# A change to a kernel

A Trainium2 kernel in Tile. Each change is traced through the code before it is run; then its result is given, and at the end why.

## The inputs

From the reference program:

~~~python
D_MODEL = 2048
BATCH = 1
SEQ = 512
DEPTH = 1
D_MIX = D_MODEL
GLA_HEADS = 4
GLA_DK = 64
GLA_DV = 128
GLA_GATE_RANK = 16
GLA_GATE_NORMALIZER = 16.0
HGRN_HEADS = 4
HGRN_DK = 128
HGRN_DV = 128
MLA_HEADS = 8
MLA_Q_RANK = 512
MLA_KV_RANK = 512
MLA_NOPE = 128
MLA_ROPE = 64
MLA_DV = 128
ROPE_THETA = 10000.0
D_FF = -(-8 * D_MODEL // (3 * 256)) * 256
CHUNK = 64
Q_BLOCK = 128
EPS = 1e-6
IN_SIZES = (
    GLA_HEADS * GLA_DK,
    GLA_HEADS * GLA_DK,
    GLA_HEADS * GLA_DV,
    GLA_GATE_RANK,
    GLA_HEADS * GLA_DV,
    HGRN_HEADS * HGRN_DK,
    HGRN_HEADS * HGRN_DK,
    HGRN_HEADS * HGRN_DV,
    HGRN_HEADS * HGRN_DV,
    MLA_Q_RANK,
    MLA_KV_RANK,
    MLA_ROPE,
)
D_IN = sum(IN_SIZES)
kernel_name = "hybrid_gla_hgrn2_mla_sandwich_trunk"
_first_inputs = setup_inputs
_narrow_inputs = setup_inputs
~~~

The reference program's inputs, by name, type and shape:

~~~text
x: float32 [1, 512, 2048]
positions: int32 [1, 512]
attn_pre_norm: float32 [1, 2048]
w_in: float32 [1, 2048, 4688]
gla_gate_w2: float32 [1, 16, 256]
gla_gate_b: float32 [1, 256]
gla_out_norm: float32 [1, 128]
hgrn_lb_logits: float32 [1, 512]
hgrn_out_norm: float32 [1, 128]
mla_q_norm: float32 [1, 512]
mla_wq_b: float32 [1, 512, 1536]
mla_kv_norm: float32 [1, 512]
mla_wkv_b: float32 [1, 512, 2048]
mla_out_norm: float32 [1, 1024]
w_out: float32 [1, 2048, 2048]
attn_post_norm: float32 [1, 2048]
ffn_pre_norm: float32 [1, 2048]
w_gate: float32 [1, 2048, 5632]
w_up: float32 [1, 2048, 5632]
w_down: float32 [1, 5632, 2048]
ffn_post_norm: float32 [1, 2048]
~~~

## The kernel

This version passes the check below. Parts that the changes do not touch are left out, as marked.

~~~python
from contextlib import ExitStack, contextmanager
import numpy as np
import concourse.bass as bass
import concourse.tile as tile
from concourse import mybir
F32 = mybir.dt.float32
F32R = mybir.dt.float32r
I32 = mybir.dt.int32
U8 = mybir.dt.uint8
AF = mybir.ActivationFunctionType
ALU = mybir.AluOpType
PSUM = bass.MemoryType.PSUM
P = 128
S = 512
D = 2048
KT = D // P
DFF = 5632
FT = DFF // P
EPS = 1e-6
NTT = S // P
NU = 62
NMIX = 17
NEXT = 24
NEA = 8
NPRE = 24
NUNIT = FT
NLAST = 6
NWARM = 0
LEVELS = (64, 32, 16, 8, 4, 2, 1)
O_GQ, O_GK, O_GV, O_GLOW, O_GOUT = 0, 256, 512, 1024, 1040
O_HQ, O_HF, O_HI, O_HOUT = 1552, 2064, 2576, 3088
O_QC, O_KVC, O_KPE = 3600, 4112, 4624
C_PRE, C_POST, C_FFN = 0, 16, 32
C_MQ, C_MKV, C_MO = 48, 52, 56
C_GO, C_HO, C_LB, C_GB = 64, 65, 66, 70
C_INVF, C_SGN = 72, 73
NCC = 74
TWO_PI = 2.0 * np.pi
M23 = float(1.5 * 2 ** 23)
M34 = float(1.5 * 2 ** 34)
def _bits12(v):
    m, e = np.frexp(v)
    return float(np.ldexp(np.floor(m * 4096.0), e - 12))
# ... lines 44 to 46 left out
class Net:
    def __init__(self, tc, t, out):
        self.tc = tc
        self.nc = tc.nc
        self.t = t
        self.out = out
        self.uid = 0
    def nm(self, s):
        self.uid += 1
        return f"{s}{self.uid}"
    def u(self, dt=F32):
        return self.U.tile([P, 512], dt, tag="u", name=self.nm("u"))
    def mx(self, dt=F32):
        return self.M.tile([P, 512], dt, tag="m", name=self.nm("m"))
    def sm(self, n=4, dt=F32):
        return self.C.tile([P, 8], dt, tag="small", name=self.nm("sm"), bufs=24)[:, :n]
    def acc(self):
        return self.PA.tile([P, 512], F32, tag="acc", name=self.nm("acc"))
    def aux(self):
        return self.PX.tile([P, 512], F32, tag="aux", name=self.nm("aux"))
    def hp(self, off=40000):
        return self.tc.high_priority(off)
    def wsplit(self, src, n=1024, pool=0):
        nc = self.nc
        with self.hp():
            st = self.R.tile([P, 1024], F32, tag="ws", name=self.nm("ws"), bufs=self.nw[0])[:, :n]
            nc.sync.dma_start(st, src)
            h = self.R.tile([P, 1024], F32R, tag="wh", name=self.nm("wh"), bufs=self.nw[1])[:, :n]
            nc.scalar.activation(h, st, AF.Copy)
            lo = self.R.tile([P, 1024], F32R, tag="wl", name=self.nm("wl"), bufs=self.nw[2])[:, :n]
            d = n - pool
            nc.vector.tensor_tensor(lo[:, :d], st[:, :d], h[:, :d], op=ALU.subtract)
            if pool:
                nc.gpsimd.tensor_tensor(lo[:, d:], st[:, d:], h[:, d:], op=ALU.subtract)
        return h, lo
    def mm3(self, ps, ah, al, bh, bl, start, stop):
        mm = self.nc.tensor.matmul
        mm(ps, lhsT=ah, rhs=bh, start=start, stop=False)
        mm(ps, lhsT=ah, rhs=bl, start=False, stop=False)
        mm(ps, lhsT=al, rhs=bh, start=False, stop=stop)
    def split(self, src, hi=None, lo=None, alloc=None):
        alloc = alloc or self.u
        hi = alloc(F32R) if hi is None else hi
        lo = alloc(F32R) if lo is None else lo
        self.nc.scalar.activation(hi, src, AF.Copy)
        self.nc.vector.tensor_tensor(lo, src, hi, op=ALU.subtract)
        return hi, lo
    def gemm_fm(self, w, blk, xs, evac, ps=None):
        nk = len(xs)
        ps = ps or [self.acc(), self.acc()]
        for kc in range(nk // 4):
            wh, wl = self.wsplit(w[blk, kc])
            for k4 in range(4):
                k = kc * 4 + k4
                xh, xl = xs[k]
                for c in range(2):
                    sl = slice(k4 * 256 + c * P, k4 * 256 + (c + 1) * P)
                    self.mm3(ps[c], wh[:, sl], wl[:, sl], xh, xl, k == 0, k == nk - 1)
        with self.hp():
            for c in range(2):
                evac(c, ps[c])
    def gemm_tm(self, w, blk, xs, evac):
        nk = len(xs)
        ps = [self.acc() for _ in range(NTT)]
        for kc in range(nk // 2):
# ... lines 112 to 120 left out
        with self.hp():
            for tt in range(NTT):
                evac(tt, ps[tt])
    def rstd(self, ss, n, cols, eng=None):
        nc = self.nc
        eng = eng or nc.vector
# ... lines 127 to 144 left out
    def colsum(self, sqs, ps=None):
        ps = self.aux()[:, :NTT] if ps is None else ps
        for tt in range(NTT):
            for i, sq in enumerate(sqs):
                self.nc.tensor.matmul(ps[:, tt:tt + 1], lhsT=sq[:, tt * P:(tt + 1) * P],
                                      rhs=self.one, start=i == 0, stop=i == len(sqs) - 1)
        return ps
    def bcast(self, r):
        ps = self.aux()
        for tt in range(NTT):
            self.nc.tensor.matmul(ps[:, tt * P:(tt + 1) * P],
                                  lhsT=r[:, tt:tt + 1].broadcast_to([P, P]),
                                  rhs=self.ident, start=True, stop=True)
        return ps
    def colrms(self, sqs, n):
        return self.rstd(self.colsum(sqs), n, NTT)
    def run(self, ctx):
        tc, nc, t = self.tc, self.nc, self.t
        E = ctx.enter_context
        self.C = E(tc.tile_pool(name="cst", bufs=1))
        self.U = E(tc.tile_pool(name="uni", bufs=NU))
        self.PA = E(tc.tile_pool(name="pacc", bufs=4, space=PSUM))
        self.PX = E(tc.tile_pool(name="paux", bufs=4, space=PSUM))
        nc.scalar.preload_act_table_set("natural_log_exp_and_others")
        self.consts()
        with self.ring(3, 2, 2), tc.tile_pool(name="mix", bufs=NMIX) as self.M:
            c = lambda shape, dt, name: self.M.tile(shape, dt, name=name, bufs=1)
            self.rmask = c([P, 512], F32, "rmask")
            self.causal = c([P, 640], F32, "causal")
            self.w2 = c([P, 256], F32, "w2")
            self.rbx = c([P, 512], F32, "rbx")
            self.kph = c([P, 512], F32R, "kph")
            self.kpl = c([P, 512], F32R, "kpl")
            self.mixer()
        with self.ring(3, 3, 3), tc.tile_pool(name="ec", bufs=1, reuse_waits="tile") as self.EC:
            self.wout()
        with self.ring(3, 2, 2), tc.tile_pool(name="ext", bufs=NEXT, reuse_waits="tile") as self.M:
            self.down()
    @contextmanager
    def ring(self, *n):
        self.nw = n
        with self.tc.tile_pool(name=self.nm("ring"), bufs=1, reuse_waits="tile") as self.R:
            yield
    def consts(self):
        nc, t = self.nc, self.t
        c = lambda shape, dt, name: self.C.tile(shape, dt, name=name)
        self.col = c([P, NCC], F32, "col")
        nc.scalar.dma_start(self.col, t["cols"])
        self.ident = c([P, P], F32, "ident")
        nc.scalar.dma_start(self.ident, t["ident"])
        self.one = c([P, 1], F32, "one")
        nc.gpsimd.memset(self.one, 1.0)
        self.lmask = c([P, 7 * 64], U8, "lmask")
    def g(self, i):
        return self.col[:, i:i + 1]
    def load_xk(self, k):
        nc, t = self.nc, self.t
        with self.hp():
            st = self.mx()
            nc.sync.dma_start(st, t["xT"][k])
            xh, xl = self.u(F32R), self.u(F32R)
            nc.scalar.activation(xh, st, AF.Copy, scale=self.g(C_PRE + k))
            nc.vector.scalar_tensor_tensor(xl, st, self.g(C_PRE + k), xh,
                                           op0=ALU.mult, op1=ALU.subtract)
            self.x.append((xh, xl))
        if k == 0:
            self.xss = st
# ... lines 212 to 215 left out
    def first_blocks(self, w, evac):
# ... lines 217 to 223 left out
        ps = [[self.acc(), self.acc()] for _ in range(2)]
        for kc in range(KT // 4):
# ... lines 226 to 241 left out
        self.rx = self.C.tile([P, NTT], F32, name="rx")
# ... lines 243 to 254 left out
    def mixer(self):
        nc, t = self.nc, self.t
        wf, wt = t["wf"], t["wt"]
        def scaled(dst, fn=None, mul=None):
            def ev(c, ps):
                o = self.u()
                dst.append(o)
                if mul is None:
                    nc.vector.tensor_tensor(o, ps, self.rbx, op=ALU.mult)
                else:
                    nc.vector.scalar_tensor_tensor(o, ps, mul, self.rbx,
                                                   op0=ALU.mult, op1=ALU.mult)
                if fn is not None:
                    nc.scalar.activation(o, o, fn)
            return ev
        def tokmaj(dst, fn=AF.Copy):
            def ev(tt, ps):
                o = self.u()
                dst.append(o)
                nc.scalar.activation(o, ps, fn, scale=self.rx[:, tt:tt + 1])
            return ev
        hf, hq, hi, gk, gq, gv, qc, kvc = ([] for _ in range(8))
# ... lines 277 to 283 left out
        def hgrn(h):
            k, b = self.hgrn_prep(h, hf[h])
            yield
            yield from self.gla_group(hq[h], k, b, 1.0, [(hi, h, 0, P, 4 + h)], done)
        def gla(p):
            b = self.gla_prep(p, kpe)
            yield
            yield from self.gla_group(gq[p], gk[p], b, 1.0 / 16.0,
                                      [(gv, 2 * p, 0, 64, 2 * p),
                                       (gv, 2 * p + 1, 64, 128, 2 * p + 1)], done)
        def weave(*gens):
            gens = list(gens)
            while gens:
                for g in list(gens):
                    if next(g, 0) == 0:
                        gens.remove(g)
# ... lines 300 to 326 left out
        def finish():
            for idx, o, r in done:
                sg = gates[2 + idx // 4]
                hs = slice(idx % 4 * P, (idx % 4 + 1) * P)
                for c in range(NTT):
                    cs = slice(c * P, (c + 1) * P)
                    nc.vector.scalar_tensor_tensor(o[:, cs], o[:, cs], r[:, c:c + 1],
                                                   sg[c][:, hs], op0=ALU.mult, op1=ALU.mult)
                y[idx] = o
# ... lines 336 to 339 left out
        for kc in range(2, 4):
            for b in range(2):
                self.wout_chunk(y, b, kc, self.wps2[b])
    def prep_lb(self):
        nc = self.nc
        lg = self.col[:, C_LB:C_LB + 4]
        c = lambda n: self.C.tile([P, 4], F32, name=n)
# ... lines 347 to 357 left out
        nc.vector.tensor_scalar(self.lbn, self.lba, -1.0, None, op0=ALU.mult)
    def softlog(self, src, bias=0.0):
        nc = self.nc
        l = self.mx()
        nc.scalar.activation(l, src, AF.Abs, bias=bias)
        nc.scalar.activation(l, l, AF.Exp, scale=-1.0)
        nc.scalar.activation(l, l, AF.Ln, bias=1.0)
        return l
    def scan(self, lg):
        b = self.mx()
        self.nc.vector.tensor_tensor_scan(b, self.rmask, lg, 0.0, op0=ALU.mult, op1=ALU.add)
        return b
    def hgrn_prep(self, h, x):
        nc = self.nc
        l = self.softlog(x)
        nc.vector.scalar_tensor_tensor(x, x, 0.0, l, op0=ALU.min, op1=ALU.subtract)
        nc.vector.tensor_scalar(x, x, self.lbc[:, h:h + 1], None, op0=ALU.add)
        l2 = self.softlog(x, self.lbn[:, h:h + 1])
        nc.vector.scalar_tensor_tensor(l, x, self.lba[:, h:h + 1], l2, op0=ALU.max, op1=ALU.add)
        b = self.scan(l)
        nc.scalar.activation(x, l, AF.Exp)
        nc.vector.tensor_scalar(x, x, -1.0, 1.0, op0=ALU.mult, op1=ALU.add)
        return x, b
    def low80(self):
        nc, t = self.nc, self.t
        ps = self.acc()
        for kc in range(2):
# ... lines 385 to 393 left out
    def gla_prep(self, p, low):
        nc = self.nc
        ps = self.aux()
        nc.tensor.matmul(ps, lhsT=self.w2[64:80, p * P:(p + 1) * P], rhs=low[64:80, :],
                         start=True, stop=True)
        z = self.mx()
        nc.scalar.activation(z, ps, AF.Identity, bias=self.g(C_GB + p))
        l = self.softlog(z)
        nc.vector.scalar_tensor_tensor(z, z, 0.0, l, op0=ALU.min, op1=ALU.subtract)
        return self.scan(z)
    def gla_group(self, q, k, b, esc, heads, done):
# ... lines 405 to 407 left out
        A = []
        for (_, _, p0, p1, _) in heads:
# ... lines 410 to 421 left out
        for li, s in enumerate(LEVELS):
# ... lines 423 to 457 left out
            else:
                qt = self.M.tile([P, 256], F32, tag="qt", name=self.nm("qt"), bufs=4)
# ... lines 460 to 487 left out
        ps = self.aux()
# ... lines 489 to 492 left out
        ps = self.aux()
# ... lines 494 to 497 left out
        st = self.mx()
# ... lines 499 to 505 left out
        ss = self.sm(NTT * nh)
        for hi, (v, vh, p0, p1, idx) in enumerate(heads):
# ... lines 508 to 526 left out
    def rope_tables(self):
# ... lines 528 to 530 left out
        V = nc.vector
# ... lines 532 to 547 left out
        V.tensor_scalar(self.cosT, r, -2.0, 1.0, op0=ALU.mult, op1=ALU.add)
    def rope(self, x, p1, y):
        nc = self.nc
        xs = self.mx()
        for b in range(0, p1, 64):
            nc.scalar.copy(xs[b:b + 32], x[b + 32:b + 64])
            nc.scalar.copy(xs[b + 32:b + 64], x[b:b + 32])
        nc.gpsimd.tensor_tensor(xs[:p1], xs[:p1], self.sinT[:p1], op=ALU.mult)
        nc.vector.tensor_tensor(y[:p1], x[:p1], self.cosT[:p1], op=ALU.mult)
        nc.vector.tensor_tensor(y[:p1], y[:p1], xs[:p1], op=ALU.add)
    def rope_k(self, low):
        nc = self.nc
        y = self.mx()
        self.rope(low, 64, y)
        nc.scalar.copy(y[64:128], y[0:64])
        self.split(y, self.kph, self.kpl)
# ... lines 564 to 573 left out
        ps = self.bcast(self.colrms(sqs[:1], 512))
        for i, x in enumerate(xs):
            nc.vector.scalar_tensor_tensor(x, x, self.g(c0 + i), ps, op0=ALU.mult, op1=ALU.mult)
    def mla(self, qn, kvn, y):
# ... lines 578 to 586 left out
                def ev_v(tt, ps):
                    o = self.u()
                    nc.scalar.copy(o, ps)
                    v.append(o)
# ... lines 591 to 644 left out
        def transp(s, nk):
            pt = self.aux()
            for c in range(0, nk, P):
                nc.tensor.transpose(pt[:, c:c + P], s[:, c:c + P], self.ident)
            pT = self.mx()
            nc.scalar.copy(pT[:, :nk], pt[:, :nk])
            return pT
# ... lines 652 to 678 left out
        NUN = 8 * NTT
# ... lines 680 to 693 left out
    def wout_chunk(self, y, b, kc, ps, ts=slice(0, S)):
        wh, wl = self.wsplit(self.t["wo"][b, kc])
        for k4 in range(4):
            k = kc * 4 + k4
            yh, yl = y[k]
            for c in range(2):
                sl = slice(k4 * 256 + c * P, k4 * 256 + (c + 1) * P)
                self.mm3(ps[c][:, ts], wh[:, sl], wl[:, sl], yh[:, ts], yl[:, ts],
                         k % 8 == 0, k % 8 == 7)
# ... lines 703 to 719 left out
    def wout(self):
        tc, nc = self.tc, self.nc
        p2 = self.wps2
        self.ms = []
        with ExitStack() as ea:
            self.M = ea.enter_context(tc.tile_pool(name="ea", bufs=NEA, reuse_waits="tile"))
            with self.hp():
                for b in range(2):
                    for c in range(2):
                        m, q = self.u(), self.mx()
                        nc.scalar.copy(m, self.wps[b][c])
                        nc.vector.tensor_copy(q, p2[b][c])
                        self.ms.append(m)
                        p2[b][c] = q
            with tc.manual_schedule(engines={mybir.EngineType.PE, mybir.EngineType.DVE,
                                             mybir.EngineType.Activation, mybir.EngineType.Pool}):
                self.bridge(p2, ea)
    def ev(self):
        return self.EC.tile([P, 256], F32, tag="ev", name=self.nm("ev"), bufs=5)
    def gv(self):
        return self.EC.tile([P, 512], F32, tag="g", name=self.nm("g"), bufs=4)
    def bridge(self, q01, ea):
        tc, nc, t, y = self.tc, self.nc, self.t, self.y
        H = (slice(0, 256), slice(256, 512))
        tt_ = nc.vector.tensor_tensor
        x2d, hd, pcd = t["x2d"], t["hd"], t["pcd"]
        ss = self.C.tile([P, 16], F32, name="ss2")
        mss = self.mx()
        ps, rs, sqs = {}, {}, {}
        hq = lambda: self.M.tile([P, 256], F32, tag="hq", name=self.nm("hq"), bufs=12)
        rm = [self.EC.tile([P, 256], F32, name=f"rm{i}") for i in range(2)]
        r2 = [self.EC.tile([P, 256], F32, name=f"r2{i}") for i in range(2)]
        def ocolsum():
            rs["o"] = self.colsum([self.ssum])
        def orstd():
            rs["o"] = self.rstd(rs["o"], 1024, NTT)
        def obcast():
            rs["o"] = self.bcast(rs["o"])
        def ocopy():
            self.rbm = self.u()
            nc.scalar.copy(self.rbm, rs["o"])
        def ofix(k):
            m, q = self.ms[k], q01[k // 2][k % 2]
            nc.gpsimd.tensor_tensor(q, q, self.rbm, op=ALU.mult)
            nc.gpsimd.tensor_tensor(m, m, q, op=ALU.add)
            sq = mss if k == 0 else q
            nc.scalar.activation(sq, m, AF.Square)
            if k:
                nc.gpsimd.tensor_tensor(mss, mss, sq, op=ALU.add)
        def wout_mm(b, kc, hf):
            def f(wh, wl):
                if kc % 2 == 0:
                    al = self.aux if kc else self.acc
                    ps[b, hf, kc // 2] = al()[:, :256], al()[:, :256]
                p = ps[b, hf, kc // 2]
                for k4 in range(4):
                    k = kc * 4 + k4
                    yh, yl = y[k]
                    for c in range(2):
                        sl = slice(k4 * 256 + c * P, k4 * 256 + (c + 1) * P)
                        self.mm3(p[c], wh[:, sl], wl[:, sl], yh[:, H[hf]], yl[:, H[hf]],
                                 k % 8 == 0, k % 8 == 7)
            return f
        def evac(b, hf):
            if hf == 0:
                self.ms += [self.u(), self.u()]
            for c in range(2):
                m = self.ms[2 * b + c][:, H[hf]]
                tt_(m, ps[b, hf, 1][c], self.rbm[:, H[hf]], op=ALU.mult)
                tt_(m, m, ps[b, hf, 0][c], op=ALU.add)
            sqs[b, hf] = []
            for c in range(2):
                sq = hq()
                nc.scalar.activation(sq, self.ms[2 * b + c][:, H[hf]], AF.Square)
                if b < 7:
                    nc.gpsimd.tensor_tensor(mss[:, H[hf]], mss[:, H[hf]], sq, op=ALU.add)
                sqs[b, hf].append(sq)
        def colsum(hf):
            p = self.aux()
            for i in range(2):
                tt = 2 * hf + i
                ws = [mss[:, tt * P:(tt + 1) * P]]
                ws += [q[:, i * P:(i + 1) * P] for q in sqs[7, hf]]
                for j, wq in enumerate(ws):
                    nc.tensor.matmul(p[:, i:i + 1], lhsT=wq, rhs=self.one,
                                     start=j == 0, stop=j == len(ws) - 1)
            rs[hf] = p[:, :2]
        def rstd(hf):
            rs[hf] = self.rstd(rs[hf], D, 2)
        def bcast(hf):
            p = self.aux()
            for i in range(2):
                nc.tensor.matmul(p[:, i * P:(i + 1) * P],
                                 lhsT=rs[hf][:, i:i + 1].broadcast_to([P, P]),
                                 rhs=self.ident, start=True, stop=True)
            rs[hf] = p[:, :256]
        def rcopy(dst, hf):
            nc.scalar.copy(dst[hf], rs[hf])
        xr = {}
        def xload(hf, k):
            xr[k] = hq()
            nc.sync.dma_start(xr[k], t["xT"][k][:, H[hf]])
        def xk(hf, k):
            m, x = self.ms[k][:, H[hf]], xr.pop(k)
            nc.vector.scalar_tensor_tensor(m, m, self.g(C_POST + k), rm[hf],
                                           op0=ALU.mult, op1=ALU.mult)
            nc.gpsimd.tensor_tensor(m, x, m, op=ALU.add)
        trp = {}
        def tr(kq, tt):
            p = trp[kq, tt] = self.aux()
            for k4 in range(4):
                nc.tensor.transpose(p[:, k4 * P:(k4 + 1) * P],
                                    self.ms[kq * 4 + k4][:, tt * P:(tt + 1) * P], self.ident)
        def trout(kq, tt):
            p = trp.pop((kq, tt))
            o, q = self.mx(), self.mx()
            nc.vector.tensor_copy(o, p)
            nc.sync.dma_start(x2d[tt, kq], o)
            nc.scalar.activation(q, p, AF.Square, accum_out=ss[:, 4 * tt + kq:4 * tt + kq + 1])
        def rstd2(hf):
            r = self.sm(2)
            nc.vector.reduce_sum(r, ss[:, 8 * hf:8 * hf + 8].rearrange("p (t k) -> p t k", t=2),
                                 axis=mybir.AxisListType.X)
            rs[hf] = self.rstd(r, D, 2)
        A = {n: [None] * 8 for n in ("A11", "A12", "A22", "S1", "S2", "S3", "S4")}
        def asplit(n, k, x):
            a = A[n][k] = self.u(F32R)
            nc.scalar.activation(a[:, :256], x, AF.Copy)
            tt_(a[:, 256:], x, a[:, :256], op=ALU.subtract)
        def uk(hf, k):
            m = self.ms[k][:, H[hf]]
            nc.vector.scalar_tensor_tensor(m, m, self.g(C_FFN + k), r2[hf],
                                           op0=ALU.mult, op1=ALU.mult)
            if hf == 0:
                asplit(("A11", "A12")[k // 8], k % 8, m)
        sv = {}
        def spair(k, part):
            a11, a21 = (self.ms[k][:, h] for h in H)
            a12, a22 = (self.ms[k + 8][:, h] for h in H)
            if part == 0:
                s1, s2, s3 = hq(), hq(), hq()
                tt_(s3, a11, a21, op=ALU.subtract)
                tt_(s1, a21, a22, op=ALU.add)
                asplit("S3", k, s3)
                tt_(s2, s1, a11, op=ALU.subtract)
                asplit("S1", k, s1)
                sv[k] = s2
            else:
                s4, s2 = hq(), sv.pop(k)
                tt_(s4, a12, s2, op=ALU.subtract)
                asplit("S2", k, s2)
                asplit("S4", k, s4)
                asplit("A22", k, a22)
        un = [{} for _ in range(NUNIT)]
        cnt = [0]
        wgu = t["wgu"]
        def raw(pool, tag, u, q):
            st = pool.tile([P, 1024], F32, tag=tag, name=self.nm(tag), bufs=3)
            nc.sync.dma_start(st, wgu[u, q])
            return st
        def sp(x, pool=0):
            h = self.R.tile([P, 1024], F32R, tag="wh", name=self.nm("wh"), bufs=self.nw[1])
            nc.scalar.activation(h, x, AF.Copy)
            lo = self.R.tile([P, 1024], F32R, tag="wl", name=self.nm("wl"), bufs=self.nw[2])
            d = 1024 - pool
            tt_(lo[:, :d], x[:, :d], h[:, :d], op=ALU.subtract)
            if pool:
                nc.gpsimd.tensor_tensor(lo[:, d:], x[:, d:], h[:, d:], op=ALU.subtract)
            return h, lo
        def tmp():
            return self.EB.tile([P, 1024], F32, tag="wt", name=self.nm("wt"), bufs=4)
        def tdiff(u, o, a, b):
            d = un[u]
            d[o] = tmp()
            tt_(d[o], d[a], d[b], op=ALU.subtract)
        def early(u, n):
            d = un[u]
            if n == 1:
                d["11"] = raw(self.R, "ws", u, 0)
            elif n == 2:
                d["21"] = raw(self.R, "ws", u, 1)
            elif n == 6:
                tdiff(u, "t2", "22", "t1")
            elif n == 7:
                tdiff(u, "t3", "22", "12")
            elif n == 3:
                tdiff(u, "t4", "t2", "21")
        def start(u):
            d = un[u]
            if u < NPRE:
                d["11"] = raw(self.R, "ws", u, 0)
            d["12"] = raw(self.EB, "wsx", u, 2)
            d["22"] = raw(self.EB, "wsx", u, 3)
            if u < NPRE:
                d["21"] = raw(self.R, "ws", u, 1)
                d["p1"], d["g"] = self.ev(), self.gv()
                nc.sync.dma_start(d["p1"], pcd[u, 0])
                nc.sync.dma_start(d["g"][:, :256], pcd[u, 1])
            tdiff(u, "t1", "12", "11")
        SRC = {1: "11", 2: "21", 6: "t2", 7: "t3", 5: "t1", 3: "22", 4: "t4"}
        KIND = {1: "A11", 2: "A12", 3: "S4", 4: "A22", 5: "S1", 6: "S2", 7: "S3"}
        def prod(u, n, pre):
            def f(wh, wl):
                cnt[0] += 1
                p = (self.acc if pre or cnt[0] % 2 else self.aux)()[:, :256]
                for k in range(8):
                    a, c = A[KIND[n]][k], slice(k * P, (k + 1) * P)
                    self.mm3(p, wh[:, c], wl[:, c], a[:, :256], a[:, 256:], k == 0, k == 7)
                un[u][n] = p
            return f
        def pevac(u, n, pre):
            d = un[u]
            p = d.pop(n)
            if n == 1:
                d["p1"] = self.ev()
                nc.scalar.copy(d["p1"], p)
                if pre:
                    nc.sync.dma_start(pcd[u, 0], d["p1"])
            elif n == 2:
                if pre:
                    c = self.ev()
                    tt_(c, p, d["p1"], op=ALU.add)
                    nc.sync.dma_start(pcd[u, 1], c)
                else:
                    d["g"] = self.gv()
                    tt_(d["g"][:, :256], p, d["p1"], op=ALU.add)
            elif n == 6:
                d["u2"] = self.ev()
                tt_(d["u2"], p, d["p1"], op=ALU.add)
            elif n == 7:
                d["u3"] = self.ev()
                tt_(d["u3"], p, d["u2"], op=ALU.add)
            elif n == 5:
                d["v"], d["u4"] = self.gv(), self.ev()
                tt_(d["u4"], p, d["u2"], op=ALU.add)
                tt_(d["v"][:, 256:], p, d["u3"], op=ALU.add)
            elif n == 3:
                tt_(d["v"][:, :256], p, d["u4"], op=ALU.add)
            else:
                tt_(d["g"][:, 256:], d["u3"], p, op=ALU.subtract)
                nc.scalar.activation(d["g"], d["g"], AF.Silu)
        def hout(u):
            d = un[u]
            tt_(d["v"], d["v"], d["g"], op=ALU.mult)
            nc.sync.dma_start(hd[u], d["v"])
            un[u] = None
        items = [(lambda b=b, kc=kc: self.wsplit(t["wo"][b, kc], 1024, 256), wout_mm(b, kc, hf))
                 for hf in range(2) for b in range(2, 8) for kc in range(4)]
        NB = 24
        pre_, post = {}, {}
        def at(d, i, f, *args):
            d.setdefault(i, []).append((f, args))
        at(post, 0, ocolsum)
        at(pre_, 2, orstd)
        at(post, 3, obcast)
        at(pre_, 5, ocopy)
        for k in range(4):
            at(pre_, 5 + 2 * k, ofix, k)
        for hf in range(2):
            o = hf * NB
            for b in range(2, 8):
                at(pre_, o + 4 * (b - 2) + 5, evac, b, hf)
            z = o + NB
            at(post, z + 1, colsum, hf)
            at(pre_, z + 3, rstd, hf)
            at(post, z + 4, bcast, hf)
            at(pre_, z + 6, rcopy, rm, hf)
            for k in range(KT):
                at(pre_, z + 4 + k // 2, xload, hf, k)
                at(pre_, z + 6 + k // 2, xk, hf, k)
            for kq in range(4):
                for tt in range(2):
                    at(post, z + 8 + 2 * kq, tr, kq, 2 * hf + tt)
                    at(pre_, z + 9 + 2 * kq + tt, trout, kq, 2 * hf + tt)
            at(pre_, z + 17, rstd2, hf)
            at(post, z + 18, bcast, hf)
            at(pre_, z + 20, rcopy, r2, hf)
            if hf == 0:
                for k in range(KT):
                    at(pre_, z + 20 + k // 2, uk, hf, k)
            else:
                for k in range(8):
                    at(pre_, z + 20 + 3 * k, uk, hf, k)
                    at(pre_, z + 20 + 3 * k, uk, hf, k + 8)
                    at(pre_, z + 21 + 3 * k, spair, k, 0)
                    at(pre_, z + 22 + 3 * k, spair, k, 1)
        for u0 in range(0, NPRE, 3):
            for n in (1, 2):
                for u in range(u0, min(u0 + 3, NPRE)):
                    i = len(items)
                    items.append((lambda u=u, n=n: self.wsplit(wgu[u, n - 1], 1024, 256),
                                  prod(u, n, True)))
                    at(pre_, i + 1, pevac, u, n, True)
        npre = len(items)
        tops = {}
        for u in range(NUNIT):
            for n in ((6, 7, 5, 3, 4) if u < NPRE else (1, 2, 6, 7, 5, 3, 4)):
                i = len(items)
                if n == 6:
                    at(tops, i - 1, start, u)
                at(tops, i, early, u, n)
                items.append((lambda u=u, n=n: sp(un[u][SRC[n]]), prod(u, n, False)))
                at(pre_, i + 1, pevac, u, n, False)
            at(pre_, i + 2, hout, u)
        ready = []
        nt = 0
        for i in range(len(items) + 2):
            for f, args in sorted(pre_.get(i, ()), key=lambda v: v[0] is not rcopy):
                f(*args)
            strassen = i + 2 >= npre
            if strassen and not nt:
                nt = npre - 1
                ea.close()
                self.EB = ea.enter_context(tc.tile_pool(name="eb", bufs=1, reuse_waits="tile"))
            while strassen and nt <= i + 3:
                for f, args in tops.get(nt, ()):
                    f(*args)
                nt += 1
            while len(ready) <= min(i + 2, len(items) - 1):
                ready.append(items[len(ready)][0]())
            if i < len(items):
                items[i][1](*ready[i])
                ready[i] = None
            for f, args in post.get(i, ()):
                f(*args)
    def down(self):
        nc, t = self.nc, self.t
        hs = []
        def load(k):
            h = self.u() if k < NU - 34 else self.mx()
            nc.sync.dma_start(h, t["hd"][k])
            hs.append(h)
        for k in range(4):
            load(k)
        gr, x2 = [], {}
        def loads():
            for i in range(4):
                gr.append(self.u())
                nc.scalar.dma_start(gr[i], t["grow"][:, i * 512:(i + 1) * 512].broadcast_to([P, 512]))
            for tt in range(NTT):
                for c in range(4):
                    x2[tt, c] = self.u()
                    nc.scalar.dma_start(x2[tt, c], t["x2d"][tt, c])
        fg, ssc = {}, {}
        def evac(p, tt, ps):
            if p == 0:
                ssc[tt] = self.C.tile([P, 4], F32, name=f"ssc{tt}")
            for c in range(2):
                cc = p * 2 + c
                f = self.u()
                nc.scalar.activation(f, ps[c], AF.Square, accum_out=ssc[tt][:, cc:cc + 1])
                nc.vector.tensor_tensor(f, ps[c], gr[cc], op=ALU.mult)
                fg[tt, cc] = f
        for p in range(2):
            ps = {tt: (self.acc(), self.aux()) for tt in range(NTT)}
            nlast = NLAST if p else 0
            for k in range(FT - nlast):
                wh, wl = self.wsplit(t["wd"][p, k])
                if p == 0 and k + 4 < FT:
                    load(k + 4)
                with self.hp():
                    hh, hl = self.split(hs[k], alloc=self.mx if p or k > 16 else self.u)
                if p == 0 and k == 24:
                    loads()
                for tt in range(NTT):
                    ts = slice(tt * P, (tt + 1) * P)
                    for c in range(2):
                        cs = slice(c * 512, (c + 1) * 512)
                        self.mm3(ps[tt][c], hh[:, ts], hl[:, ts], wh[:, cs], wl[:, cs],
                                 k == 0, k == FT - 1)
            if not p:
                for tt in range(NTT):
                    evac(p, tt, ps[tt])
                continue
            last = []
            for k in range(FT - nlast, FT):
                with self.hp():
                    st = self.R.tile([P, 1024], F32, tag="ws", name=self.nm("ws"), bufs=self.nw[0])
                    nc.sync.dma_start(st, t["wd"][p, k])
                    last.append((self.split(hs[k], alloc=self.mx), [self.split(st[:, :512]),
                                                     self.split(st[:, 512:])]))
            for tt in range(NTT):
                ts = slice(tt * P, (tt + 1) * P)
                for i, ((hh, hl), w) in enumerate(last):
                    for c in range(2):
                        self.mm3(ps[tt][c], hh[:, ts], hl[:, ts], *w[c], False, i == nlast - 1)
                evac(p, tt, ps[tt])
                ss = self.sm(1)
                nc.vector.reduce_sum(ss, ssc[tt], axis=mybir.AxisListType.X)
                r = self.rstd(ss, D, 1)
                for cc in range(4):
                    nc.vector.scalar_tensor_tensor(fg[tt, cc], fg[tt, cc], r, x2[tt, cc],
                                                   op0=ALU.mult, op1=ALU.add)
                    nc.sync.dma_start(self.out[tt * P:(tt + 1) * P, cc * 512:(cc + 1) * 512],
                                      fg[tt, cc])
def _fm(w, cols=None):
    if cols is not None:
        w = w[:, cols]
    k, n = w.shape
    return np.ascontiguousarray(
        w.reshape(k // 512, 4, P, n // 256, 256).transpose(3, 0, 2, 1, 4)
    ).reshape(n // 256, k // 512, P, 1024)
def _tm(w, cols):
    w = w[:, cols]
    k, n = w.shape
    return np.ascontiguousarray(
        w.reshape(k // 256, 2, P, n // 512, 512).transpose(3, 0, 2, 1, 4)
    ).reshape(n // 512, k // 256, P, 1024)
def _r(a, n):
    return np.arange(a, a + n)
def _layout(i):
# ... lines 1131 to 1161 left out
    T = lambda n: f[n][0].reshape(-1, P).T
    invf = np.float32(10000.0) ** (-np.arange(0, 64, 2, dtype=np.float32) / np.float32(64.0))
    sgn = np.where(np.arange(P) % 64 < 32, -1.0, 1.0).astype(np.float32)
    a["cols"] = np.ascontiguousarray(np.concatenate([
        T("attn_pre_norm"), T("attn_post_norm"), T("ffn_pre_norm"), T("mla_q_norm"),
        T("mla_kv_norm"), T("mla_out_norm"), T("gla_out_norm"), T("hgrn_out_norm"),
        T("hgrn_lb_logits"), T("gla_gate_b"), np.tile(invf, 4)[:, None], sgn[:, None]], axis=1))
# ... lines 1169 to 1177 left out
def kernel(**inputs):
# ... lines 1179 to 1182 left out
    t = {n: nc.dram_tensor(n + "_in", v.shape, mybir.dt.from_np(v.dtype),
                           kind="ExternalInput").ap() for n, v in arrays.items()}
    for n, shape in (("x2d", (4, 4, P, 512)), ("hd", (FT, P, 512)), ("pcd", (NPRE, 2, P, 256))):
        t[n] = nc.dram_tensor(n, shape, F32, kind="Internal").ap()
    out = nc.dram_tensor("out_y", (S, D), F32, kind="ExternalOutput").ap()
# ... lines 1188 to 1192 left out
~~~

## The check

Each version is built for the chip and then run in the instruction-level simulator with its race detector on. The run must end, and the outputs must be finite and agree with the reference within bounds. A version can fail by a data race, a semaphore race, a deadlock, NaN or inf, wrong values, a read of memory that it has not written, or a refusal by the build. The simulator fills memory that was never written with NaN and refuses most reads of bytes that still belong to an earlier tile. Tile gives a tile its slot at its first write; tiles of one tag take their slots in the order in which the code first writes them, while other ready work may be reordered; a deadlock over slots is found when the kernel is built. The race detector takes semaphore waits and drains, with what follows from them, as order. Queue order serves between TensorE's matmuls and transposes, except in the row-tile case below; on another engine it does not order a compute instruction's write after an earlier compute instruction's read, whatever the distance. It also counts as data races, when nothing orders them, two engines on one PSUM bank and 32-partition quadrant, reads included; two matmuls from different row tiles of one tiling mode into one bank and quadrant; and two Pool instructions in which different Q7 cores both read or both write the same 16 partitions, the cores being counted from each operand's start partition. A wait on an engine's compute instruction covers its earlier compute instructions. Most reads of SBUF or PSUM bytes last written under another tensor's name are refused, padding included.

## Change 1, to the kernel above

~~~diff
--- before.py
+++ after.py
@@ -1,4 +1,4 @@
-from contextlib import ExitStack, contextmanager
+from contextlib import ExitStack
 import numpy as np
 import concourse.bass as bass
 import concourse.tile as tile
@@ -19,10 +19,12 @@
 EPS = 1e-6
 NTT = S // P
 NU = 62
-NMIX = 17
-NEXT = 24
+NMIX = 15
+NEXT = 22
+NR = 3
+NHU = 30
 NEA = 8
-NPRE = 24
+NPRE = 26
 NUNIT = FT
 NLAST = 6
 NWARM = 0
@@ -59,26 +61,34 @@
     def mx(self, dt=F32):
         return self.M.tile([P, 512], dt, tag="m", name=self.nm("m"))
     def sm(self, n=4, dt=F32):
-        return self.C.tile([P, 8], dt, tag="small", name=self.nm("sm"), bufs=24)[:, :n]
+        return self.C.tile([P, 8], dt, tag="small", name=self.nm("sm"), bufs=20)[:, :n]
     def acc(self):
         return self.PA.tile([P, 512], F32, tag="acc", name=self.nm("acc"))
     def aux(self):
         return self.PX.tile([P, 512], F32, tag="aux", name=self.nm("aux"))
     def hp(self, off=40000):
         return self.tc.high_priority(off)
-    def wsplit(self, src, n=1024, pool=0):
+    def wload(self, src, n=1024):
+        st = self.R.tile([P, 1024], F32, tag="ws", name=self.nm("ws"), bufs=NR)[:, :n]
+        self.nc.sync.dma_start(st, src)
+        return st
+    def whi(self, st, n=1024):
+        h = self.R.tile([P, 1024], F32R, tag="wh", name=self.nm("wh"), bufs=NR)[:, :n]
+        self.nc.scalar.activation(h, st, AF.Copy)
+        return h
+    def wlo(self, st, h, n=1024, pool=0):
         nc = self.nc
+        lo = self.R.tile([P, 1024], F32R, tag="wl", name=self.nm("wl"), bufs=NR)[:, :n]
+        d = n - pool
+        nc.vector.tensor_tensor(lo[:, :d], st[:, :d], h[:, :d], op=ALU.subtract)
+        if pool:
+            nc.gpsimd.tensor_tensor(lo[:, d:], st[:, d:], h[:, d:], op=ALU.subtract)
+        return lo
+    def wsplit(self, src, n=1024):
         with self.hp():
-            st = self.R.tile([P, 1024], F32, tag="ws", name=self.nm("ws"), bufs=self.nw[0])[:, :n]
-            nc.sync.dma_start(st, src)
-            h = self.R.tile([P, 1024], F32R, tag="wh", name=self.nm("wh"), bufs=self.nw[1])[:, :n]
-            nc.scalar.activation(h, st, AF.Copy)
-            lo = self.R.tile([P, 1024], F32R, tag="wl", name=self.nm("wl"), bufs=self.nw[2])[:, :n]
-            d = n - pool
-            nc.vector.tensor_tensor(lo[:, :d], st[:, :d], h[:, :d], op=ALU.subtract)
-            if pool:
-                nc.gpsimd.tensor_tensor(lo[:, d:], st[:, d:], h[:, d:], op=ALU.subtract)
-        return h, lo
+            st = self.wload(src, n)
+            h = self.whi(st, n)
+            return h, self.wlo(st, h, n)
     def mm3(self, ps, ah, al, bh, bl, start, stop):
         mm = self.nc.tensor.matmul
         mm(ps, lhsT=ah, rhs=bh, start=start, stop=False)
@@ -162,12 +172,13 @@
         tc, nc, t = self.tc, self.nc, self.t
         E = ctx.enter_context
         self.C = E(tc.tile_pool(name="cst", bufs=1))
+        self.R = E(tc.tile_pool(name="ring", bufs=1))
         self.U = E(tc.tile_pool(name="uni", bufs=NU))
         self.PA = E(tc.tile_pool(name="pacc", bufs=4, space=PSUM))
         self.PX = E(tc.tile_pool(name="paux", bufs=4, space=PSUM))
         nc.scalar.preload_act_table_set("natural_log_exp_and_others")
         self.consts()
-        with self.ring(3, 2, 2), tc.tile_pool(name="mix", bufs=NMIX) as self.M:
+        with tc.tile_pool(name="mix", bufs=NMIX) as self.M:
             c = lambda shape, dt, name: self.M.tile(shape, dt, name=name, bufs=1)
             self.rmask = c([P, 512], F32, "rmask")
             self.causal = c([P, 640], F32, "causal")
@@ -176,15 +187,10 @@
             self.kph = c([P, 512], F32R, "kph")
             self.kpl = c([P, 512], F32R, "kpl")
             self.mixer()
-        with self.ring(3, 3, 3), tc.tile_pool(name="ec", bufs=1, reuse_waits="tile") as self.EC:
+        with tc.tile_pool(name="ec", bufs=1, reuse_waits="tile") as self.EC:
             self.wout()
-        with self.ring(3, 2, 2), tc.tile_pool(name="ext", bufs=NEXT, reuse_waits="tile") as self.M:
+        with tc.tile_pool(name="ext", bufs=NEXT, reuse_waits="tile") as self.M:
             self.down()
-    @contextmanager
-    def ring(self, *n):
-        self.nw = n
-        with self.tc.tile_pool(name=self.nm("ring"), bufs=1, reuse_waits="tile") as self.R:
-            yield
     def consts(self):
         nc, t = self.nc, self.t
         c = lambda shape, dt, name: self.C.tile(shape, dt, name=name)
@@ -746,9 +752,12 @@
         ss = self.C.tile([P, 16], F32, name="ss2")
         mss = self.mx()
         ps, rs, sqs = {}, {}, {}
+        pre_, post, cur = {}, {}, [0]
         hq = lambda: self.M.tile([P, 256], F32, tag="hq", name=self.nm("hq"), bufs=12)
         rm = [self.EC.tile([P, 256], F32, name=f"rm{i}") for i in range(2)]
         r2 = [self.EC.tile([P, 256], F32, name=f"r2{i}") for i in range(2)]
+        def at(d, i, f, *args):
+            d.setdefault(i, []).append((f, args))
         def ocolsum():
             rs["o"] = self.colsum([self.ssum])
         def orstd():
@@ -783,10 +792,11 @@
         def evac(b, hf):
             if hf == 0:
                 self.ms += [self.u(), self.u()]
+            m = [self.ms[2 * b + c][:, H[hf]] for c in range(2)]
             for c in range(2):
-                m = self.ms[2 * b + c][:, H[hf]]
-                tt_(m, ps[b, hf, 1][c], self.rbm[:, H[hf]], op=ALU.mult)
-                tt_(m, m, ps[b, hf, 0][c], op=ALU.add)
+                tt_(m[c], ps[b, hf, 1][c], self.rbm[:, H[hf]], op=ALU.mult)
+            for c in range(2):
+                tt_(m[c], m[c], ps[b, hf, 0][c], op=ALU.add)
             sqs[b, hf] = []
             for c in range(2):
                 sq = hq()
@@ -833,9 +843,9 @@
         def trout(kq, tt):
             p = trp.pop((kq, tt))
             o, q = self.mx(), self.mx()
-            nc.vector.tensor_copy(o, p)
+            nc.scalar.copy(o, p)
             nc.sync.dma_start(x2d[tt, kq], o)
-            nc.scalar.activation(q, p, AF.Square, accum_out=ss[:, 4 * tt + kq:4 * tt + kq + 1])
+            nc.scalar.activation(q, o, AF.Square, accum_out=ss[:, 4 * tt + kq:4 * tt + kq + 1])
         def rstd2(hf):
             r = self.sm(2)
             nc.vector.reduce_sum(r, ss[:, 8 * hf:8 * hf + 8].rearrange("p (t k) -> p t k", t=2),
@@ -845,7 +855,7 @@
         def asplit(n, k, x):
             a = A[n][k] = self.u(F32R)
             nc.scalar.activation(a[:, :256], x, AF.Copy)
-            tt_(a[:, 256:], x, a[:, :256], op=ALU.subtract)
+            at(pre_, cur[0] + 1, tt_, a[:, 256:], x, a[:, :256], ALU.subtract)
         def uk(hf, k):
             m = self.ms[k][:, H[hf]]
             nc.vector.scalar_tensor_tensor(m, m, self.g(C_FFN + k), r2[hf],
@@ -873,19 +883,6 @@
         un = [{} for _ in range(NUNIT)]
         cnt = [0]
         wgu = t["wgu"]
-        def raw(pool, tag, u, q):
-            st = pool.tile([P, 1024], F32, tag=tag, name=self.nm(tag), bufs=3)
-            nc.sync.dma_start(st, wgu[u, q])
-            return st
-        def sp(x, pool=0):
-            h = self.R.tile([P, 1024], F32R, tag="wh", name=self.nm("wh"), bufs=self.nw[1])
-            nc.scalar.activation(h, x, AF.Copy)
-            lo = self.R.tile([P, 1024], F32R, tag="wl", name=self.nm("wl"), bufs=self.nw[2])
-            d = 1024 - pool
-            tt_(lo[:, :d], x[:, :d], h[:, :d], op=ALU.subtract)
-            if pool:
-                nc.gpsimd.tensor_tensor(lo[:, d:], x[:, d:], h[:, d:], op=ALU.subtract)
-            return h, lo
         def tmp():
             return self.EB.tile([P, 1024], F32, tag="wt", name=self.nm("wt"), bufs=4)
         def tdiff(u, o, a, b):
@@ -893,29 +890,27 @@
             d[o] = tmp()
             tt_(d[o], d[a], d[b], op=ALU.subtract)
         def early(u, n):
-            d = un[u]
-            if n == 1:
-                d["11"] = raw(self.R, "ws", u, 0)
-            elif n == 2:
-                d["21"] = raw(self.R, "ws", u, 1)
+            if n < 3:
+                un[u][SRC[n]] = self.wload(wgu[u, n - 1])
             elif n == 6:
                 tdiff(u, "t2", "22", "t1")
             elif n == 7:
                 tdiff(u, "t3", "22", "12")
             elif n == 3:
                 tdiff(u, "t4", "t2", "21")
-        def start(u):
+        def raws(u):
             d = un[u]
             if u < NPRE:
-                d["11"] = raw(self.R, "ws", u, 0)
-            d["12"] = raw(self.EB, "wsx", u, 2)
-            d["22"] = raw(self.EB, "wsx", u, 3)
+                d["11"] = self.wload(wgu[u, 0])
+            for q in (2, 3):
+                st = self.EB.tile([P, 1024], F32, tag="wsx", name=self.nm("wsx"), bufs=3)
+                nc.sync.dma_start(st, wgu[u, q])
+                d["12" if q == 2 else "22"] = st
             if u < NPRE:
-                d["21"] = raw(self.R, "ws", u, 1)
+                d["21"] = self.wload(wgu[u, 1])
                 d["p1"], d["g"] = self.ev(), self.gv()
                 nc.sync.dma_start(d["p1"], pcd[u, 0])
                 nc.sync.dma_start(d["g"][:, :256], pcd[u, 1])
-            tdiff(u, "t1", "12", "11")
         SRC = {1: "11", 2: "21", 6: "t2", 7: "t3", 5: "t1", 3: "22", 4: "t4"}
         KIND = {1: "A11", 2: "A12", 3: "S4", 4: "A22", 5: "S1", 6: "S2", 7: "S3"}
         def prod(u, n, pre):
@@ -937,9 +932,8 @@
                     nc.sync.dma_start(pcd[u, 0], d["p1"])
             elif n == 2:
                 if pre:
-                    c = self.ev()
-                    tt_(c, p, d["p1"], op=ALU.add)
-                    nc.sync.dma_start(pcd[u, 1], c)
+                    tt_(d["p1"], p, d["p1"], op=ALU.add)
+                    nc.sync.dma_start(pcd[u, 1], d["p1"])
                 else:
                     d["g"] = self.gv()
                     tt_(d["g"][:, :256], p, d["p1"], op=ALU.add)
@@ -950,11 +944,11 @@
                 d["u3"] = self.ev()
                 tt_(d["u3"], p, d["u2"], op=ALU.add)
             elif n == 5:
-                d["v"], d["u4"] = self.gv(), self.ev()
-                tt_(d["u4"], p, d["u2"], op=ALU.add)
+                d["v"] = self.gv()
+                tt_(d["v"][:, :256], p, d["u2"], op=ALU.add)
                 tt_(d["v"][:, 256:], p, d["u3"], op=ALU.add)
             elif n == 3:
-                tt_(d["v"][:, :256], p, d["u4"], op=ALU.add)
+                tt_(d["v"][:, :256], p, d["v"][:, :256], op=ALU.add)
             else:
                 tt_(d["g"][:, 256:], d["u3"], p, op=ALU.subtract)
                 nc.scalar.activation(d["g"], d["g"], AF.Silu)
@@ -963,12 +957,9 @@
             tt_(d["v"], d["v"], d["g"], op=ALU.mult)
             nc.sync.dma_start(hd[u], d["v"])
             un[u] = None
-        items = [(lambda b=b, kc=kc: self.wsplit(t["wo"][b, kc], 1024, 256), wout_mm(b, kc, hf))
+        items = [(lambda b=b, kc=kc: self.wload(t["wo"][b, kc]), wout_mm(b, kc, hf), 256)
                  for hf in range(2) for b in range(2, 8) for kc in range(4)]
         NB = 24
-        pre_, post = {}, {}
-        def at(d, i, f, *args):
-            d.setdefault(i, []).append((f, args))
         at(post, 0, ocolsum)
         at(pre_, 2, orstd)
         at(post, 3, obcast)
@@ -989,8 +980,8 @@
                 at(pre_, z + 6 + k // 2, xk, hf, k)
             for kq in range(4):
                 for tt in range(2):
-                    at(post, z + 8 + 2 * kq, tr, kq, 2 * hf + tt)
-                    at(pre_, z + 9 + 2 * kq + tt, trout, kq, 2 * hf + tt)
+                    at(post, z + 9 + 2 * kq, tr, kq, 2 * hf + tt)
+                    at(pre_, z + 10 + 2 * kq, trout, kq, 2 * hf + tt)
             at(pre_, z + 17, rstd2, hf)
             at(post, z + 18, bcast, hf)
             at(pre_, z + 20, rcopy, r2, hf)
@@ -1003,12 +994,11 @@
                     at(pre_, z + 20 + 3 * k, uk, hf, k + 8)
                     at(pre_, z + 21 + 3 * k, spair, k, 0)
                     at(pre_, z + 22 + 3 * k, spair, k, 1)
-        for u0 in range(0, NPRE, 3):
+        for u0 in range(0, NPRE, 4):
             for n in (1, 2):
-                for u in range(u0, min(u0 + 3, NPRE)):
+                for u in range(u0, min(u0 + 4, NPRE)):
                     i = len(items)
-                    items.append((lambda u=u, n=n: self.wsplit(wgu[u, n - 1], 1024, 256),
-                                  prod(u, n, True)))
+                    items.append((lambda u=u, n=n: self.wload(wgu[u, n - 1]), prod(u, n, True), 256))
                     at(pre_, i + 1, pevac, u, n, True)
         npre = len(items)
         tops = {}
@@ -1016,37 +1006,44 @@
             for n in ((6, 7, 5, 3, 4) if u < NPRE else (1, 2, 6, 7, 5, 3, 4)):
                 i = len(items)
                 if n == 6:
-                    at(tops, i - 1, start, u)
+                    at(tops, i - 2, raws, u)
+                    at(tops, i - 1, tdiff, u, "t1", "12", "11")
                 at(tops, i, early, u, n)
-                items.append((lambda u=u, n=n: sp(un[u][SRC[n]]), prod(u, n, False)))
+                items.append((lambda u=u, n=n: un[u][SRC[n]], prod(u, n, False), 0))
                 at(pre_, i + 1, pevac, u, n, False)
             at(pre_, i + 2, hout, u)
-        ready = []
+        srcs, his, los = [], [], []
         nt = 0
         for i in range(len(items) + 2):
+            cur[0] = i
+            n = min(i + 3, len(items))
+            while len(srcs) < n:
+                srcs.append(items[len(srcs)][0]())
+            while len(his) < n:
+                his.append(self.whi(srcs[len(his)]))
             for f, args in sorted(pre_.get(i, ()), key=lambda v: v[0] is not rcopy):
                 f(*args)
-            strassen = i + 2 >= npre
-            if strassen and not nt:
-                nt = npre - 1
+            if i + 5 == npre:
+                nt = npre - 2
                 ea.close()
                 self.EB = ea.enter_context(tc.tile_pool(name="eb", bufs=1, reuse_waits="tile"))
-            while strassen and nt <= i + 3:
+            while nt and nt <= i + 3:
                 for f, args in tops.get(nt, ()):
                     f(*args)
                 nt += 1
-            while len(ready) <= min(i + 2, len(items) - 1):
-                ready.append(items[len(ready)][0]())
+            while len(los) < n:
+                j = len(los)
+                los.append(self.wlo(srcs[j], his[j], 1024, items[j][2]))
             if i < len(items):
-                items[i][1](*ready[i])
-                ready[i] = None
+                items[i][1](his[i], los[i])
+                his[i] = los[i] = srcs[i] = None
             for f, args in post.get(i, ()):
                 f(*args)
     def down(self):
         nc, t = self.nc, self.t
         hs = []
         def load(k):
-            h = self.u() if k < NU - 34 else self.mx()
+            h = self.u() if k < NHU else self.mx()
             nc.sync.dma_start(h, t["hd"][k])
             hs.append(h)
         for k in range(4):
@@ -1094,8 +1091,7 @@
             last = []
             for k in range(FT - nlast, FT):
                 with self.hp():
-                    st = self.R.tile([P, 1024], F32, tag="ws", name=self.nm("ws"), bufs=self.nw[0])
-                    nc.sync.dma_start(st, t["wd"][p, k])
+                    st = self.wload(t["wd"][p, k])
                     last.append((self.split(hs[k], alloc=self.mx), [self.split(st[:, :512]),
                                                      self.split(st[:, 512:])]))
             for tt in range(NTT):
~~~

### Trace

1. Hunks in order.
- Import of `contextmanager` dropped. Constants: NMIX 17→15, NEXT 24→22, NR=3, NHU=30, NPRE 24→26.
- Tag "small" goes from 24 to 20 buffers.
- `wsplit` is cut into `wload`/`whi`/`wlo`, with 3 slots each of "ws", "wh", "wl".
- `run`: one permanent ring pool; `ring` and `self.nw` are gone.
- `bridge`: `at`, `pre_`, `post` move up, and `cur` is added. `evac` groups its multiplies. `trout` runs on ScalarE only.
- `asplit` defers its low half. `raw`/`sp` are removed, `start` becomes `raws` plus a separate `tdiff`.
- `pevac` drops `c` and "u4". `tr`/`trout` shift. Groups of 4 units. New main loop.
- `down`: NHU split of `hs`, `wload` for the last weights.

2. Space, in KiB per partition. "uni" 124 and ring 3·3·4 = 36 give 160. Mixer: 15·2 = 30, rmask 2, causal 2.5, w2 1, rbx 2, kph/kpl 4, qt 4, so 45.5 and 205.5 in all. The passing mixer had 28+124+34+15.5 = 201.5. Bridge: rm 2, r2 2, ev 5, g 8 is 17; "ea" 16+12 = 28; total 205, unchanged. "eb" is 12+16 = 28. Down: 160+44 = 204.

Visible constants in bytes, padded to 32: col 320, ident 512, one 32, lmask 448, small 640, rx 32, ss2 64, ssc 128, together 2176. 205.5 KiB is 210432; the sum is 212608 against about 208 KiB, about 212,800. That leaves about 200 bytes for `prep_lb`'s [P,4] tiles, about 6 of them. Its three named tiles fit; the others are left out. Compared with the visible peak before (205 KiB plus 128 bytes more of "small"), growth is 384 bytes. Tight, with no overflow shown.

3. Do users of `self.nw` or of `pool=` remain? The printed ones are gone: `wout_chunk` and `gemm_fm` call `wsplit` with one argument, `down` likewise. `gemm_tm` and `first_blocks` are partly left out.

4. Ring rotation in the bridge. At iteration i, `n = min(i + 3, len(items))`. At i=0, sources, highs and lows 0..2 fill three slots. At i=1, `srcs[3]` takes source 0's slot, whose readers `whi` and `wlo` ran at i=0. `his[3]` needs item 0's matmuls done, issued at i=0. `los[3]` likewise. Every slot wait points to an earlier instruction in code order, so the manual order has no cycle here. `whi` moving before `pre_` keeps that property.

5. Deferred low halves: is any A read by a matmul before its low half exists? First product item is 48. For hf=0, z=24, `uk` k runs at 44+k//2. A11 (k 0..7) highs are at 44..47, lows at 45..48. `pre_[48]` precedes item 48's matmuls. A12 highs are at 48..51, lows at 49..52. With groups of four, n=2 starts at item 52, and `pre_[52]` precedes it. Exact, but held.

6. Are the deferred inputs still intact? `spair(k,0)` is at 69+3k, its lows at 70+3k, appended after `spair(k,1)`, which only reads `s2`, `a12`, `a22` and writes `s4`. The second lows fall at 71+3k beside `uk` of k+1 and k+9, which write other `ms` tiles. For k=7 the final lows are at 92. `ea.close()` is at i=95, so all "hq" readers precede it. Live "hq" there is at most about four to seven of 12. Adding to `pre_` at `cur[0] + 1` never touches the list being walked. The operation is passed positionally in fourth place, after output and two inputs; all printed calls name it `op=`. The usual signature has it there, but no printed line proves it.

7. U slots: A11/A12 take 16 while `ms` holds 16. Later after k pairs A has 16+5k and `ms` 16−2k, which ends at 56 of 62. The deferral only delays the release of `ms[k+8]` by one iteration.

8. `tr` at post z+9+2kq needs `xk` of k=4kq+3, at z+7+2kq: earlier. `trout` is at z+10+2kq, last at z+16, before `rstd2` at z+17. Aux banks, hf=0: item 34 takes two after `trout` at 34 freed two; `tr` at post 35 makes four; `trout` 36 and `evac` 37 free them; post 37 two, item 38 two. Never above 4. `trout` copies PSUM to `o` on ScalarE and squares `o`. The Trainium skill's DVE page gives a same-engine read-after-write as unsafe without a wait (a ScalarE case included), and Tile supplies it from its access tracking. Two `trout`s use 4 "m" tiles beside `mss`: 5 of 8, the `q` tiles being done by 11.

9. Transition. npre = 48+52 = 100. At i=95, `nt = 98`: `raws(0)` runs. ws holds sources 95, 96, 97; "11" and "21" take those of 95 and 96, whose `wlo` ran at 93 and 94. i=96: source 98 takes 97's slot (`wlo` at 95), then `tdiff` t1 reads "11". i=97: source 99 takes "11"'s slot, already released by code order; then t2 is made. i=98: `srcs[100]` finds "t2". Does a lookup ever precede its key? t3 is made at 98 and looked up at 99; t1 at 96 and 100; "22" at 95 and 101; t4 at 100 and 102. All held.

10. Middle trip, u=1, base 105. `tops[103]` holds `early(0,3)`, then `raws(1)`, at i=100. "21" of unit 0 is last read by t4 just before. wsx: unit 0's "12" ended at 98, the third slot is free, "22" is still live until 101: three slots suffice. wt: t1(1) at 101 finds a freed slot, since t3(0)'s `wlo` ran at 99 and t1(0)'s at the end of 100. Unit 26, base 230: `tops[230]` is `early(26,1)` then `raws`, at 227, and `srcs[230]` is at 228; t1 at 228, t2 at 229, `srcs[232]` at 230. The list ends at 356 items and n is capped.

11. ev and g. A pre group holds four p1; the in-place add reuses it after `pcd[u, 0]`'s DMA read, an access Tile orders. At i=95 four p1 plus `raws(0)`'s make five of 5; p1(24) at 97 reuses unit 20's, finished at 93. Main phase, unit base b: p1, u2, u3, next p1 is at most four. g: at b+5 live are g(u), v(u), g(u+1), g(u+2), exactly four; v(u+1) at b+8 follows `hout(u)` at b+6. "u4" in `v[:, :256]` carries p5+u2, then p3 is added: the same sum. `pcd[u, 1]` still gets p1 plus product 2.

12. `evac` writes both `m` tiles, then adds: same arithmetic, separate banks.

13. `down`: hs takes 30 "u", gr 4, x2 16, first `fg` 8: 58 of 62. "m" in pass 0: 14 plus splits, 22−14 = 8 spare as before. Tail: 6 hs plus 12 split halves is 18, below 22. "u" in the tail: 4+16+8+24 and 8 more is 60.

14. Mixer with 15 "m" tiles and 20 "small": users in `gla_group`, `scores`, `mla` and `rstd` are partly left out, so slot liveness there cannot be counted.

15. Weighing: no printed line gives a failure. The riskiest new access is the deferred low half of A12 for k 14 and 15 at iteration 52, closed by `pre_` running before `items[i][1](his[i], los[i])`. Remaining risk is a slot shortage in the mixer or a few hundred bytes of space. The forecast is a pass.

Verdict before the run: it passes the check (chance of passing: 80 in 100).

### Result

The version passed the check.

## Why change 1 passed

A near version read memory that it had not written, or went out of bounds:

~~~text
RuntimeError: Attempt to read data for sbuf tensor u1439_7575 (id: 1172) accessed memory that's potentially conflicting with
  - u971_4980 (line 60, 
~~~

From that version to this one:

~~~diff
--- before.py
+++ after.py
@@ -982,17 +982,17 @@
                 for tt in range(2):
                     at(post, z + 9 + 2 * kq, tr, kq, 2 * hf + tt)
-                    at(pre_, z + 10 + 2 * kq + tt, trout, kq, 2 * hf + tt)
-            at(pre_, z + 18, rstd2, hf)
-            at(post, z + 19, bcast, hf)
-            at(pre_, z + 21, rcopy, r2, hf)
+                    at(pre_, z + 10 + 2 * kq, trout, kq, 2 * hf + tt)
+            at(pre_, z + 17, rstd2, hf)
+            at(post, z + 18, bcast, hf)
+            at(pre_, z + 20, rcopy, r2, hf)
             if hf == 0:
                 for k in range(KT):
-                    at(pre_, z + 21 + k // 2, uk, hf, k)
+                    at(pre_, z + 20 + k // 2, uk, hf, k)
             else:
                 for k in range(8):
-                    at(pre_, z + 21 + 3 * k, uk, hf, k)
-                    at(pre_, z + 21 + 3 * k, uk, hf, k + 8)
-                    at(pre_, z + 22 + 3 * k, spair, k, 0)
-                    at(pre_, z + 23 + 3 * k, spair, k, 1)
+                    at(pre_, z + 20 + 3 * k, uk, hf, k)
+                    at(pre_, z + 20 + 3 * k, uk, hf, k + 8)
+                    at(pre_, z + 21 + 3 * k, spair, k, 0)
+                    at(pre_, z + 22 + 3 * k, spair, k, 1)
         for u0 in range(0, NPRE, 4):
             for n in (1, 2):
~~~

The place most likely to break is the deferred low half: `at(pre_, cur[0] + 1, tt_, a[:, 256:], x, a[:, :256], ALU.subtract)`. With `z = 24`, `at(pre_, z + 20 + k // 2, uk, hf, k)` runs A11's `uk` at 44 to 47, so its low halves come at 45 to 48. A12's run at 48 to 51, with low halves at 49 to 52. The n=1 products start at item 48 and the n=2 products at item 52. Both margins are zero and hold only because `pre_` runs before `items[i][1](his[i], los[i])`.

The near version had `z + 21 + k // 2`. The low halves for k = 6 and 7 then came at 49, after product 48 had read `a[:, 256:]`, and those for k = 14 and 15 at 53, after product 52. Tile orders a read only behind writes already issued in the code, so the matmul read a half whose slot still held an older "u" tile. The message says this with `u1439_7575` and `u971_4980`; which A tile is u1439 is not printed, likely one of these. The check's rule decides it: most reads of bytes last written under another tensor's name are refused, this one among them.

Moving the second `trout` of each pair from `z + 11 + 2 * kq` to `z + 10 + 2 * kq`, where the first already was, let `rstd2`, `bcast`, `rcopy` and `uk` all come one item earlier. The kernel before the change wrote the low half at once inside `asplit`.

On a chip. No chip run of this version is shown, and a pass in the simulator leaves that open.

The trace in hindsight. The forecast was right. Step 5 decided it, with the right numbers for both halves, and step 15 named the A12 case. The A11 case, low halves at 48 for product 48, is equally tight.
Step 6: "only reads `s2`, `a12`, `a22` and writes `s4`" is false. `spair(k,1)` also reads `s4` through `asplit("S4", k, s4)` and writes the high halves of new S2, S4 and A22 tiles. None of these is an input of the pending S3 and S1 low halves, so the conclusion stands.
The pass settles the doubts of step 2 on space, step 3 on hidden users of `self.nw`, step 6 on the positional operation, and step 14 on 15 "m" and 20 "small" slots. Steps 2, 3 and 14 met left-out lines.

To carry over. When half of a tile's write is deferred by one item in a hand-placed schedule, add the delay to the last producer's index and compare it with the first consumer's item, for each group of tiles.
